# A change to a kernel

A Trainium2 kernel in Tile for eight cores. Each change is traced through the code before it is run; then its result is given, and at the end why.

## The reference

~~~python
import math
import jax, jax.numpy as jnp
from jax import lax
import numpy as np
D_MODEL = 1024
BATCH = 1
SEQ = 1024
DEPTH = 1
D_MIX = D_MODEL
POOL_WINDOWS = (2, 4, 8, 16)
POOL_GROUPS = len(POOL_WINDOWS)
POOL_CH = 64
POOL_WIDTH = POOL_GROUPS * POOL_CH
MAX_WIN = max(POOL_WINDOWS)
HGRN_WIDTH = D_MIX - POOL_WIDTH
HGRN_HEAD_DIM = 128
HGRN_HEADS = HGRN_WIDTH // HGRN_HEAD_DIM
CHUNK = 64
D_FF = 4 * D_MODEL
RMS_EPS = 1e-5
IN_WIDTH = POOL_WIDTH + 4 * HGRN_WIDTH
kernel_name = "hymba_pool_hgrn2_hybrid"
def rms_norm(x, g, eps=RMS_EPS):
    xf = x.astype(jnp.float32)
    y = xf * lax.rsqrt(jnp.mean(xf * xf, axis=-1, keepdims=True) + eps)
    return (y * g.astype(jnp.float32)).astype(x.dtype)
def pool_mixer(u, w, scale):
    B, S, _ = u.shape
    uf = u.astype(jnp.float32)
    c = jnp.cumsum(uf, axis=1)
    cp = jnp.pad(c, ((0, 0), (MAX_WIN, 0), (0, 0)))
    t = jnp.arange(S)
    groups = []
    for gi, win in enumerate(POOL_WINDOWS):
        lo, hi = gi * POOL_CH, (gi + 1) * POOL_CH
        win_sum = c[:, :, lo:hi] - cp[:, MAX_WIN - win:MAX_WIN - win + S, lo:hi]
        cnt = jnp.minimum(t + 1, win).astype(jnp.float32)[None, :, None]
        groups.append(win_sum / cnt - uf[:, :, lo:hi])
    p = jnp.stack(groups, axis=2)
    y = jnp.einsum('bsgc,gcd->bsgd', p, w.astype(jnp.float32)).reshape(B, S, POOL_WIDTH)
    return (y * scale.astype(jnp.float32)).astype(u.dtype)
def _to_chunks(t, B, S):
    return t.reshape(B, S // CHUNK, CHUNK, HGRN_HEADS, HGRN_HEAD_DIM).transpose(1, 0, 3, 2, 4)
def hgrn2_mixer(q_raw, f_raw, i_raw, g_raw, lb, norm_g):
    B, S, _ = q_raw.shape
    z = f_raw.astype(jnp.float32)
    lbf = lb.astype(jnp.float32)
    log_f = jnp.logaddexp(jnp.log(lbf), jnp.log1p(-lbf) + jax.nn.log_sigmoid(z))
    k = (1.0 - lbf) * jax.nn.sigmoid(-z)
    q = jax.nn.silu(q_raw.astype(jnp.float32))
    v = i_raw.astype(jnp.float32)
    qc, kc, vc, fc = (_to_chunks(a, B, S) for a in (q, k, v, log_f))
    causal = jnp.tril(jnp.ones((CHUNK, CHUNK), dtype=bool))[None, None, :, :, None]
    def chunk_step(state, inp):
        qb, kb, vb, lfb = inp
        b = jnp.cumsum(lfb, axis=2)
        diff = jnp.where(causal, b[:, :, :, None, :] - b[:, :, None, :, :], -jnp.inf)
        scores = jnp.einsum('bhtk,bhsk,bhtsk->bhts', qb, kb, jnp.exp(diff))
        o = (jnp.einsum('bhts,bhsv->bhtv', scores, vb)
             + jnp.einsum('bhtk,bhkv->bhtv', qb * jnp.exp(b), state))
        b_last = b[:, :, -1:, :]
        new_state = (jnp.exp(b_last[:, :, 0, :])[..., None] * state
                     + jnp.einsum('bhsk,bhsv->bhkv', kb * jnp.exp(b_last - b), vb))
        return new_state, o
    s0 = jnp.zeros((B, HGRN_HEADS, HGRN_HEAD_DIM, HGRN_HEAD_DIM), jnp.float32)
    _, o = lax.scan(chunk_step, s0, (qc, kc, vc, fc))
    o = o.transpose(1, 0, 3, 2, 4).reshape(B, S, HGRN_HEADS, HGRN_HEAD_DIM)
    o = o * lax.rsqrt(jnp.mean(o * o, axis=-1, keepdims=True) + RMS_EPS)
    o = o.reshape(B, S, HGRN_WIDTH) * norm_g.astype(jnp.float32)
    o = o * jax.nn.silu(g_raw.astype(jnp.float32))
    return o.astype(q_raw.dtype)
def setup_float32(seed: int = 0) -> dict:
    key = jax.random.key(0)
    ks = jax.random.split(key, 12)
    f32 = jnp.float32
    x = jax.random.normal(ks[0], (BATCH, SEQ, D_MODEL), f32)
    norm_mix_g = 1.0 + 0.05 * jax.random.normal(ks[1], (DEPTH, D_MODEL), f32)
    w_in = jax.random.normal(ks[2], (DEPTH, D_MODEL, IN_WIDTH), f32) * D_MODEL ** -0.5
    pool_w = jax.random.normal(ks[3], (DEPTH, POOL_GROUPS, POOL_CH, POOL_CH), f32) * POOL_CH ** -0.5
    pool_scale = 1.0 + 0.1 * jax.random.normal(ks[4], (DEPTH, POOL_WIDTH), f32)
    hgrn_lb_logits = 0.5 * jax.random.normal(ks[5], (DEPTH, HGRN_WIDTH), f32)
    hgrn_norm_g = 1.0 + 0.05 * jax.random.normal(ks[6], (DEPTH, HGRN_WIDTH), f32)
    w_out = jax.random.normal(ks[7], (DEPTH, D_MIX, D_MODEL), f32) * D_MIX ** -0.5
    norm_mlp_g = 1.0 + 0.05 * jax.random.normal(ks[8], (DEPTH, D_MODEL), f32)
    w_up = jax.random.normal(ks[9], (DEPTH, D_MODEL, D_FF), f32) * D_MODEL ** -0.5
    w_down = jax.random.normal(ks[10], (DEPTH, D_FF, D_MODEL), f32) * D_FF ** -0.5
    final_norm_g = 1.0 + 0.05 * jax.random.normal(ks[11], (D_MODEL,), f32)
    return {"x": x, "norm_mix_g": norm_mix_g, "w_in": w_in, "pool_w": pool_w,
            "pool_scale": pool_scale, "hgrn_lb_logits": hgrn_lb_logits,
            "hgrn_norm_g": hgrn_norm_g, "w_out": w_out, "norm_mlp_g": norm_mlp_g,
            "w_up": w_up, "w_down": w_down, "final_norm_g": final_norm_g}
def reference_float32(x, norm_mix_g, w_in, pool_w, pool_scale, hgrn_lb_logits, hgrn_norm_g,
              w_out, norm_mlp_g, w_up, w_down, final_norm_g):
    lb_cum = jnp.cumsum(jax.nn.softmax(hgrn_lb_logits.astype(jnp.float32), axis=0), axis=0)
    lower_bounds = lb_cum - lb_cum[0:1]
    splits = [POOL_WIDTH + j * HGRN_WIDTH for j in range(4)]
    for l in range(DEPTH):
        h = rms_norm(x, norm_mix_g[l])
        u = h @ w_in[l]
        u_pool, q_raw, f_raw, i_raw, g_raw = jnp.split(u, splits, axis=-1)
        y_pool = pool_mixer(u_pool, pool_w[l], pool_scale[l])
        y_hgrn = hgrn2_mixer(q_raw, f_raw, i_raw, g_raw, lower_bounds[l], hgrn_norm_g[l])
        x = x + jnp.concatenate([y_pool, y_hgrn], axis=-1) @ w_out[l]
        h2 = rms_norm(x, norm_mlp_g[l])
        x = x + jnp.square(jax.nn.relu(h2 @ w_up[l])) @ w_down[l]
    return rms_norm(x, final_norm_g)
_drawn_inputs = setup_float32
def setup_float32(seed=0):
    import zlib
    import numpy as np
    out = dict(_drawn_inputs(seed))
    spreads = {}
    factors = {}
    for name, (base, spread) in spreads.items():
        noise = np.random.default_rng([zlib.crc32(name.encode()), seed]).standard_normal(out[name].shape)
        drawn = base * np.exp(spread * noise) if base else spread * noise
        out[name] = __import__('jax').numpy.asarray(drawn.astype(out[name].dtype))
    for name, factor in factors.items():
        out[name] = (out[name] * factor).astype(out[name].dtype)
    return out
def setup_inputs():
    return {k: jnp.asarray(v).astype(jnp.bfloat16) for k, v in setup_float32(0).items()}
def reference(**inputs):
    out = reference_float32(**{k: v.astype(jnp.float32) for k, v in inputs.items()})
    return jax.tree.map(lambda v: v.astype(jnp.bfloat16), out)
~~~

## The kernel

This version passes the check below. Parts that the changes do not touch are left out, as marked.

~~~python
import ml_dtypes
import numpy as np
import concourse.bass as bass
from concourse import mybir
from concourse.libnrt import (
    PhysicalAddress,
    get_dma_mask_from_physical,
    logical_to_physical_core_id,
)
BF = mybir.dt.bfloat16
F32 = mybir.dt.float32
ACT = mybir.ActivationFunctionType
OP = mybir.AluOpType
POOL_ENG = mybir.EngineType.Pool
EPS = 1e-5
def input_shard_spec():
    return {
        "x": (None, ("core_a", "core_b"), None),
        "pool_w": (None, "hbm", None, None),
        "pool_scale": (None, "hbm"),
        "hgrn_norm_g": (None, "hbm"),
        "w_up": (None, None, "hbm"),
        "w_down": (None, None, "hbm"),
    }
def _level_masks():
    s = np.arange(128)[:, None]
    j = np.arange(64)[None, :]
    cols = []
    for l in range(6):
        m = 1 << l
        cols.append((s // (2 * m) == j // m) & (s % (2 * m) < m))
    return np.concatenate(cols + [np.eye(128) > 0], axis=1).astype(ml_dtypes.bfloat16)
def _pool_bands():
    bf = ml_dtypes.bfloat16
    s, t = np.arange(128)[:, None], np.arange(128)[None, :]
    out = np.zeros((8, 128, 576), bf)
    for r in range(8):
        for g in range(2):
            win = ((2, 4), (8, 16))[r % 2][g]
            inside = (s <= t) & (s > t - win)
            cnt = np.minimum(t + 1, win) if r < 2 else np.full_like(t, win)
            first = (inside / cnt - (s == t)).astype(np.float32)
            high = first.astype(bf)
            out[r, :, g * 128 : g * 128 + 128] = high
            out[r, :, 256 + g * 128 : 384 + g * 128] = inside / win - (s == t)
            out[r, :, 512 + g * 16 : 528 + g * 16] = (first - high.astype(np.float32))[:, :16]
            out[r, :, 544 + g * 16 : 560 + g * 16] = ((s - 128 > t - win) / win)[:, :16]
    return out
def _gate(tc, dma, inst, why):
    tc.add_manual_dep(
        dma.ins, inst.ins.name,
        mybir.DependencyInfo(mybir.DependencyClass.Sync, mybir.DependencyReason.DATA), reason=why,
    )
def _peer(arm, rank):
    base = arm.logical - arm.logical % 8
    phys = logical_to_physical_core_id(base + rank, arm.node_id_4, trn_type="TRN2")
    return PhysicalAddress.from_phys(phys), get_dma_mask_from_physical(arm.pa.phys, phys)
def _bits(mask):
    return bin(mask).count("1")
def _low_bits(mask, n):
    picked = [e for e in range(16) if mask >> e & 1][:n]
    assert len(picked) == n
    return sum(1 << e for e in picked)
def kernel(tc, ins, outs):
    nc = tc.nc
# ... lines 66 to 69 left out
    with (
        tc.sbuf_pool(name="wts", bufs=1) as wp,
        tc.sbuf_pool(name="act", bufs=1) as ap,
        tc.sbuf_pool(name="rot", bufs=2) as rp,
        tc.psum_pool(name="psum", bufs=8) as pp,
        tc.manual_schedule(
            engines={mybir.EngineType.PE, mybir.EngineType.Activation, mybir.EngineType.DVE, POOL_ENG}
        ),
    ):
        def bank(shape, dt=F32, name="ps"):
            return pp.tile(shape, dt, name=name, tag="ps")
        warm_in = wp.tile([128, 128], BF, name="warm_in")
        nc.vector.memset(warm_in[:], 1.0)
        def keep_warm(n):
            ps = bank([128, 4, 128], name="warm")
            for _ in range(n):
                nc.tensor.matmul(
                    ps[:], warm_in[:], warm_in[:].unsqueeze(1).broadcast_to([128, 4, 128]), start=True, stop=True
                )
        keep_warm(8)
        xt = ap.tile([128, 2, 1024], BF, name="xt")
        xv = ins["x"][0].rearrange("(t p) d -> p t d", p=128)
        nc.sync.dma_start(out=xt[:, 0], in_=xv[:, 0])
        pid = nc.sync.partition_id()
        ident = wp.tile([128, 128], BF, name="ident_sb")
        nc.scalar.dma_start(out=xt[:, 1], in_=xv[:, 1])
        nc.scalar.preload_act_table_set("sigmoid_and_others")
        nc.scalar.dma_start(out=ident[:], in_=ident_d[:, :])
        gmix = wp.tile([8, 128], BF, name="gmix")
        nc.scalar.dma_start(out=gmix[:], in_=ins["norm_mix_g"].rearrange("o (k p) -> (o k) p", p=128))
        pid_act = nc.scalar.partition_id()
        c_sp = nc.sync.snap(pid & 1)
        o_sp = nc.sync.snap((pid + 1) & 1)
        w_in = wp.tile([128, 8, 1664], BF, name="w_in_sb")
        wv = ins["w_in"][0].rearrange("(k p) c -> p k c", p=128)
        def load_in(dst, base, width):
            nc.sync.dma_start(
                out=w_in[:, :, dst : dst + width], in_=wv[:, :, bass.ds(c_sp * width + base, width)]
            )
        F_, V_, Q_, G_, P_ = 0, 384, 768, 1152, 1536
        for k in (slice(0, 4), slice(4, 8)):
            nc.sync.dma_start(
                out=w_in[:, k, F_ : F_ + 384], in_=wv[:, k, bass.ds(c_sp * 384 + 1024, 384)]
            )
        load_in(Q_, 256, 384)
        load_in(V_, 1792, 384)
        load_in(P_, 0, 128)
        pscale = wp.tile([128, 1], BF, name="pscale")
        nc.sync.dma_start(out=pscale[:], in_=ins["pool_scale"].rearrange("o p -> p o"))
        ghn = wp.tile([128, 3], BF, name="ghn")
        nc.sync.dma_start(out=ghn[:], in_=ins["hgrn_norm_g"].rearrange("o (k p) -> p (o k)", p=128))
        gmlp = wp.tile([128, 4], BF, name="gmlp")
        nc.sync.dma_start(out=gmlp[:], in_=ins["norm_mlp_g"][0, bass.ds(c_sp * 512, 512)].rearrange("(k p) -> p k", p=128))
        load_in(G_, 2560, 384)
        bands = wp.tile([128, 576], BF, name="bands")
        nc.sync.dma_start(out=bands[:], in_=bands_d[bass.ds(pid, 1), :, :].rearrange("o p f -> p (o f)"))
        masks = wp.tile([128, 512], BF, name="masks")
        nc.sync.dma_start(out=masks[:], in_=masks_d[:, :])
        pw = wp.tile([128, 128], BF, name="pw")
        nc.vector.memset(pw[:], 0.0)
        for g in range(2):
            nc.sync.dma_start(out=pw[g * 64 : g * 64 + 64, g * 64 : g * 64 + 64], in_=ins["pool_w"][0, g])
        eps = wp.tile([128, 1], F32, name="eps")
        nc.vector.memset(eps[:], EPS)
        mhalf = wp.tile([128, 1], F32, name="mhalf")
        nc.vector.memset(mhalf[:], -0.5)
        ones = wp.tile([128, 128], BF, name="ones")
        nc.vector.memset(ones[:], 1.0)
        got = ap.tile([128, 3, 388], BF, name="got")
        halo = ap.tile([128, 128], BF, name="halo")
        nc.gpsimd.memset(got[:, :, 0:384], 0.0)
        nc.gpsimd.memset(got[:, :, 384:388], 1.0)
        nc.gpsimd.memset(halo[:], 0.0)
        yT = [ap.tile([128, 4, 128], BF, name=f"yT{t}") for t in range(2)]
        yTo = [ap.tile([128, 4, 128], BF, name=f"yTo{t}") for t in range(2)]
        h2To = [ap.tile([128, 4, 128], BF, name=f"h2To{t}") for t in range(2)]
        sro = ap.tile([128, 2], F32, name="sro")
        aTo = [[ap.tile([128, 8, 128], BF, name=f"aTo{t}{i}") for i in range(2)] for t in range(2)]
        sqo = [ap.tile([128, 1], F32, name=f"sqo{i}") for i in range(3)]
        fin = [ap.tile([128, 4, 2, 512], BF, name=f"fin{t}") for t in range(2)]
        yos = [ap.tile([128, 512], BF, name=f"yo{t}") for t in range(2)]
        shared = [got, halo, *yTo, *h2To, sro, *aTo[0], *aTo[1], *sqo, *fin]
        shared = [b[:] for b in shared]
        collective = tc.collective(replica_groups=[list(range(8))], shared_outs=shared, sems=15)
        cc = collective.__enter__()
        (s_state, s_halo, s_y0, s_y1, s_h0, s_h1, s_r, s_a0, s_a1, s_q0, s_q1, s_q2, s_f0, s_f1, s_f2) = cc.sems
        xo = wp.tile([128, 2, 512], BF, name="xo")
        nc.sync.dma_start(
            out=xo[:], in_=ins["x"][0, :, bass.ds(c_sp * 512, 512)].rearrange("(t p) d -> p t d", p=128)
        )
        w_out = [wp.tile([128, 4, 512], BF, name=f"w_out{i}") for i in range(2)]
        w_up = [wp.tile([128, 4, 2048], BF, name=f"w_up{i}") for i in range(2)]
        w_down = [wp.tile([128, 16, 512], BF, name="w_down0"), None]
        for i, r in enumerate((c_sp, o_sp)):
            own = bass.ds(c_sp * 512, 512)
            nc.sync.dma_start(out=w_out[i][:, 0], in_=ins["w_out"][0, bass.ds(r * 128, 128), own])
            nc.sync.dma_start(
                out=w_out[i][:, 1:4],
                in_=ins["w_out"][0, bass.ds(r * 384 + 256, 384), own].rearrange("(k p) n -> p k n", p=128),
            )
        gfin = wp.tile([128, 512], BF, name="gfin")
        def load_up(i, q, after, width=512):
            cols = slice(int(q * 512), int(q * 512) + width)
            dma = nc.sync.dma_start(
                out=w_up[i][:, :, cols],
                in_=ins["w_up"][0, bass.ds((c_sp, o_sp)[i] * 512, 512), cols].rearrange("(k p) c -> p k c", p=128),
            )
            if after is not None:
                _gate(tc, dma, after, "exchange first")
        def load_down(half, h, after):
            dma = nc.sync.dma_start(
                out=w_down[half][:, h * 8 : h * 8 + 8],
                in_=ins["w_down"][0, bass.ds((c_sp, o_sp)[half] * 2048 + h * 1024, 1024), :].rearrange(
                    "(k p) n -> p k n", p=128
                ),
            )
            _gate(tc, dma, after, "exchange first")
        def sum_sq(src, junk, on_act, ss):
            if on_act:
                nc.scalar.activation(junk, src, ACT.Square, scale=1.0 / 32, accum_out=ss)
            else:
                nc.vector.scalar_tensor_tensor(junk, src, 1.0 / 1024, src, OP.mult, OP.mult, accum_out=ss)
        def rstd_start(s2, add):
            rs = rp.tile([128, 1], F32, name="rs")
            add.tensor_scalar(rs[:], s2[:, 0:1], s2[:, 1:2], EPS, OP.add, OP.add)
            nc.gpsimd.tensor_tensor(rs[:], rs[:], mhalf[:], OP.pow)
            return rs
        def rstd_act(s2):
            rs = rp.tile([128, 1], F32, name="rs")
            nc.scalar.activation(rs[:], s2[:, 1:2], ACT.Ln, bias=s2[:, 2:3])
            nc.scalar.activation(rs[:], rs[:], ACT.Exp, scale=-0.5)
            return rs
        def transpose_in(hn, gain, dst, between=None):
            ps = [bank([128, 3, 128], BF) for _ in range(3)]
            for k in range(8):
                j = (0, 0, 0, 1, 1, 2, 2, 2)[k]
                nc.tensor.transpose(ps[j][:, k - (0, 3, 5)[j]], hn[:, k * 128 : k * 128 + 128], ident[:])
            for k in (slice(0, 3), slice(3, 5)):
                if k.start and between is not None:
                    between()
                n = k.stop - k.start
                nc.vector.tensor_tensor(
                    dst[:, k], ps[k.start // 3][:, :n], gain[:, k].unsqueeze(2).broadcast_to([128, n, 128]), OP.mult
                )
            for k in range(5, 8):
                nc.scalar.activation(dst[:, k], ps[2][:, k - 5], ACT.Copy, scale=gain[:, k : k + 1])
        mix = tc.sbuf_pool(name="mix", bufs=1)
        mp = mix.__enter__()
        gmix32 = wp.tile([128, 8], F32, name="gmix32")
        gmlp32 = wp.tile([128, 4], F32, name="gmlp32")
        pscale32 = wp.tile([128, 1], F32, name="pscale32")
        hT = mp.tile([128, 8, 256], BF, name="hT")
        hns, rss = [], []
        for t in range(2):
            hn = rp.tile([128, 1024], BF, name="hn")
            s2 = rp.tile([128, 2], F32, name="s2")
            sum_sq(xt[:, t, 0:512], hn[:, 0:512], True, s2[:, 0:1])
            sum_sq(xt[:, t, 512:1024], hn[:, 512:1024], False, s2[:, 1:2])
            hns.append(hn)
            rss.append(rstd_start(s2, nc.gpsimd if t else nc.vector))
        ps = bank([128, 8], BF, name="gT")
        nc.tensor.transpose(ps[:], gmix[:], ident[0:8, 0:8])
        nc.scalar.copy(gmix32[:], ps[:])
        keep_warm(1)
        ghn32 = wp.tile([128, 3], F32, name="ghn32")
        nc.vector.tensor_scalar(hns[0][:, 0:512], xt[:, 0, 0:512], rss[0][:], None, OP.mult)
        nc.scalar.activation(hns[0][:, 512:1024], xt[:, 0, 512:1024], ACT.Copy, scale=rss[0][:])
        transpose_in(
            hns[0], gmix32, hT[:, :, 0:128],
            lambda: nc.vector.tensor_scalar(hns[1][:], xt[:, 1], rss[1][:], None, OP.mult),
        )
        def proj_T(off):
            ps = bank([128, 256])
            for k in range(8):
                nc.tensor.matmul(
                    ps[:], w_in[:, k, off : off + 128], hT[:, k], start=(k == 0), stop=(k == 7)
                )
            return ps
        T0 = mp.tile([128, 3, 256], F32, name="T0")
        T0b = mp.tile([128, 3, 256], BF, name="T0b")
        K0 = mp.tile([128, 3, 256], BF, name="K0")
        qr = mp.tile([128, 3, 256], BF, name="qr")
        Q0 = mp.tile([128, 3, 256], BF, name="Q0")
        V = mp.tile([128, 2, 384], BF, name="V")
        G1 = mp.tile([128, 3, 256], BF, name="G1")
        def proj_tok(ps, t, off, width):
            for k in range(8):
                nc.tensor.matmul(
                    ps, hT[:, k, t * 128 : t * 128 + 128], w_in[:, k, off : off + width],
                    start=(k == 0), stop=(k == 7),
                )
        def blocks(x, m, heads=slice(0, 3)):
            return x[:, heads].rearrange("p h t -> p (h t)").rearrange("p (b two m) -> p b two m", two=2, m=m)
        A6 = mp.tile([128, 6, 64], BF, name="A6")
        nc.gpsimd.memset(A6[64:128], 0.0)
        Ts = [mp.tile([128, 3, 256 >> l], F32, name=f"T{l}") if l else T0 for l in range(8)]
        Ks = [mp.tile([128, 3, 256], BF, name=f"K{l}") if l else K0 for l in range(8)]
        Qs = [mp.tile([128, 3, 256], BF, name=f"Q{l}") if l else Q0 for l in range(8)]
        T7 = Ts[7]
        def pair_up(l, eng, heads=slice(0, 3)):
            Tl = blocks(Ts[l], 1, heads)
            eng.tensor_tensor(
                Ts[l + 1][:, heads].rearrange("p h t -> p (h t)"), Tl[:, :, 0, 0], Tl[:, :, 1, 0], OP.mult
            )
        def climb(X, l, side, copy, heads=slice(0, 3)):
            m = 1 << l
            src, dst, Tl = blocks(X[l], m, heads), blocks(X[l + 1], m, heads), blocks(Ts[l], 1, heads)
            nb = src.shape[1]
            copy(dst[:, :, 1 - side], src[:, :, 1 - side])
            nc.vector.tensor_tensor(
                dst[:, :, side], src[:, :, side], Tl[:, :, 1 - side].broadcast_to([128, nb, m]), OP.mult
            )
        act_copy, pool_copy = nc.scalar.copy, nc.gpsimd.tensor_copy
        psF = [bank([128, 256]) for h in range(3)]
        def forget(t, h, k):
            nc.tensor.matmul(
                psF[h][:, t * 128 : t * 128 + 128], w_in[:, k, F_ + h * 128 : F_ + h * 128 + 128],
                hT[:, k, t * 128 : t * 128 + 128], start=(k == 0), stop=(k == 4),
            )
# ... lines 289 to 296 left out
        for h in range(3):
            one = slice(h, h + 1)
            nc.scalar.activation(T0[:, h], psF[h][:], ACT.Sigmoid)
            nc.scalar.activation(K0[:, h], psF[h][:], ACT.Sigmoid, scale=-1.0)
            climb(Ks, 0, 0, pool_copy, one)
            pair_up(0, nc.vector, one)
            pair_up(1, nc.gpsimd, one)
            climb(Ks, 1, 0, pool_copy, one)
        for h in range(3):
            nc.scalar.activation(T0b[:, h], psF[h][:], ACT.Sigmoid)
        nc.scalar.preload_act_table_set("silu_and_others")
        pair_up(2, nc.gpsimd)
        climb(Ks, 2, 0, pool_copy)
        for l in range(3, 7):
            pair_up(l, nc.gpsimd)
        psQ = [proj_T(Q_ + h * 128) for h in range(3)]
        for h in range(3):
            nc.scalar.activation(qr[:, h], psQ[h][:], ACT.Silu)
        climb(Ks, 3, 0, act_copy)
        nc.vector.tensor_tensor(Q0[:], qr[:], T0b[:], OP.mult)
        psV = [bank([128, 384]) for t in range(2)]
        for t in range(2):
            proj_tok(psV[t][:], t, V_, 384)
        pay = ap.tile([128, 516], BF, name="pay")
        u_tok = [mp.tile([128, 128], BF, name="u_tok0")[:], pay[:, 388:516]]
# ... lines 322 to 332 left out
        dT = mp.tile([128, 3, 128], BF, name="dT")
        nc.gpsimd.tensor_tensor(
            dT[:], ident[:].unsqueeze(1).broadcast_to([128, 3, 128]),
            T7[:, :, 1:2].broadcast_to([128, 3, 128]), OP.mult,
        )
        nc.gpsimd.tensor_tensor(pay[:, 384:387], T7[:, :, 0], T7[:, :, 1], OP.mult)
        nc.gpsimd.memset(pay[:, 387:388], 0.0)
        climb(Qs, 3, 1, pool_copy)
        for t in range(2):
            nc.scalar.copy(u_tok[t], psP[:, t])
        KT = mp.tile([128, 6, 128], BF, name="KT")
# ... lines 344 to 348 left out
        U = [None, None]
        U0 = mp.tile([128, 3, 128], BF, name="U0")
        A = [[mp.tile([128, 512], BF, name=f"A{h}{c}") for c in range(2)] for h in range(3)]
        sc = [[None, None] for _ in range(3)]
        def chunk_state(c, h, stop):
            nc.tensor.matmul(
                U[c][:, h], KT[:, c * 3 + h], V[:, c, h * 128 : h * 128 + 128], start=True, stop=stop
            )
        def gate_proj(h):
            ps = proj_T(G_ + h * 128)
            nc.scalar.activation(G1[:, h], ps[:], ACT.Silu)
            if h == 1:
                for g in range(2):
                    nc.scalar.activation(G1[:, g], G1[:, g], ACT.Copy, scale=ghn32[:, g : g + 1])
# ... lines 363 to 375 left out
        def masked(h, c):
            nc.vector.tensor_tensor(A[h][c][:], sc[h][c][:], masks[:], OP.mult)
        psG0 = bank([128, 256])
        def gate0(ks):
            for k in ks:
                nc.tensor.matmul(psG0[:], w_in[:, k, G_ : G_ + 128], hT[:, k], start=(k == 0), stop=(k == 7))
# ... lines 382 to 388 left out
        for arm in tc.SwitchCoreId([POOL_ENG], n=512):
# ... lines 390 to 406 left out
        for arm in tc.SwitchCoreId([POOL_ENG], n=512):
# ... lines 408 to 423 left out
        def load_up_half(i, q, after):
            load_up(i, q, after, 256)
        def after_send(loads):
            sent = nc.gpsimd.memset(rp.tile([1, 1], F32, name="sent")[:], 0.0)
            for load, *args in loads:
                load(*args, sent)
        after_send([(load_up, 0, 0), (load_up, 0, 1), (load_up, 0, 2), (load_up_half, 0, 3)])
        Q8 = mp.tile([128, 3, 128], BF, name="Q8")
# ... lines 432 to 443 left out
        raw = mp.tile([128, 512], BF, name="raw")
# ... lines 445 to 449 left out
        for arm in tc.SwitchCoreId([POOL_ENG], n=512):
            before = arm.logical % 8 // 2
            if before:
                cc.wait_inc(s_state, 4 * before, acquire=[got[:]])
                cc.wait_inc(s_halo, 4, acquire=[halo[:]])
        wj = mp.tile([128, 2, 3], F32, name="wj")
        nc.gpsimd.tensor_copy(wj[:], got[:, 1:3, 384:387])
# ... lines 457 to 474 left out
        pT = mp.tile([128, 256], BF, name="pT")
        part = mp.tile([128, 3, 128], F32, name="state_part")
        S0 = mp.tile([128, 3, 128], BF, name="S0")
# ... lines 478 to 504 left out
        def chunk_state_out(c):
            ps = po[c]
            for h in range(3):
# ... lines 508 to 511 left out
                nc.tensor.matmul(
                    ps[:, h], S0[:, h], Q8[:, h] if c else Qs[7][:, h, 0:128],
                    start=False, stop=True, skip_group_check=True,
                )
            sq = mp.tile([128, 3, 128], BF, name=f"sq{c}")
            nc.scalar.activation(sq[:], ps[:], ACT.Square)
            sqs.append(sq)
        def chunk_norm(c):
            pn = bank([128, 3, 128])
            nc.tensor.matmul(pn[:], ones[:], sqs[c][:], start=True, stop=True)
            rs = mp.tile([128, 3, 128], F32, name=f"rso{c}")
            nc.scalar.activation(rs[:], pn[:], ACT.Ln, scale=1.0 / 128, bias=eps[:])
            rso.append(rs)
        def chunk_rstd(c):
            nc.scalar.activation(rso[c][:], rso[c][:], ACT.Exp, scale=-0.5)
        def chunk_gate(c):
            tok = slice(c * 128, c * 128 + 128)
            og = mp.tile([128, 3, 128], F32, name=f"og{c}")
            nc.vector.tensor_tensor(og[:], po[c][:], G1[:, :, tok], OP.mult)
            ogs.append(og)
        def chunk_y(c):
            nc.vector.tensor_tensor(yT[c][:, 1:4], ogs[c][:], rso[c][:], OP.mult)
        def pair_send(src, dst, sem):
            for arm in tc.SwitchCoreId([POOL_ENG], n=512):
                pa, mask = _peer(arm, (arm.logical % 8) ^ 1)
                assert mask == 0xFFFF
                cc.remote_dma(dst, src, remote_sem=sem, pid=pa.pnc, routing_id=pa.rid, dma_engine_mask=mask)
        po.append(bank([128, 3, 128]))
        chunk_out(0, range(3))
        po.append(bank([128, 3, 128]))
        chunk_state_out(0)
        chunk_out(1, (0,))
        for g in range(2):
            rows, ch = slice(g * 64, g * 64 + 64), slice(g * 64, g * 64 + 64)
            nc.tensor.matmul(
                psB[rows, 0:16], halo[96:128, ch], bands[96:128, 544 + g * 16 : 560 + g * 16],
                start=False, stop=True, skip_group_check=True,
            )
# ... lines 550 to 556 left out
        def pool_y(t):
            nc.vector.tensor_scalar(
                yT[t][:, 0], psY[:, t * 128 : t * 128 + 128], pscale32[:], None, OP.mult
            )
        pool_y(0)
        chunk_out(1, (2,))
        chunk_state_out(1)
        chunk_y(0)
        pair_send(yT[0][:], yTo[0][:], s_y0)
        pool_y(1)
        chunk_gate(1)
        halves = (slice(0, 256), slice(256, 512))
        opss = [[bank([128, 256]) for n in range(2)] for t in range(2)]
        def add_x(t):
            for n in range(2):
                nc.tensor.matmul(
                    opss[t][n][:], ident[:], xo[:, t, halves[n]], start=True, stop=False, skip_group_check=True
                )
        def out_proj(t, i):
            src = (yT, yTo)[i][t]
            for n in range(2):
                for k in range(4):
                    nc.tensor.matmul(
                        opss[t][n][:], src[:, k], w_out[i][:, k, halves[n]],
                        start=False, stop=(i == 1 and k == 3), skip_group_check=True,
                    )
        add_x(0)
# ... lines 584 to 587 left out
        chunk_y(1)
        pair_send(yT[1][:], yTo[1][:], s_y1)
        mix.__exit__(None, None, None)
        late = tc.sbuf_pool(name="late", bufs=1, reuse_waits="tile")
        lp = late.__enter__()
        w_down[1] = lp.tile([128, 16, 512], BF, name="w_down1")
        x1b = [lp.tile([128, 512], BF, name=f"x1b{t}") for t in range(2)]
        h2T = [lp.tile([128, 4, 128], BF, name=f"h2T{t}") for t in range(2)]
        aT = [[lp.tile([128, 8, 128], BF, name=f"aT{t}{i}") for i in range(2)] for t in range(2)]
        x1 = [lp.tile([128, 512], F32, name=f"x1_{t}") for t in range(2)]
        x2 = [lp.tile([128, 512], F32, name=f"x2_{t}") for t in range(2)]
        x2g = [lp.tile([128, 512], F32, name=f"x2g{t}") for t in range(2)]
        junk = lp.tile([128, 512], BF, name="junk")
        ssx = lp.tile([128, 2, 2], F32, name="ssx")
        def residual(t):
            nc.vector.tensor_copy(x1b[t][:, halves[0]], opss[t][0][:])
            nc.scalar.copy(x1b[t][:, halves[1]], opss[t][1][:])
        def residual_T(t):
            ps = [bank([128, 2, 128], BF) for n in range(2)]
            for k in range(4):
                nc.tensor.transpose(ps[k // 2][:, k % 2], x1b[t][:, k * 128 : k * 128 + 128], ident[:])
            nc.vector.tensor_tensor(
                h2T[t][:, 0:2], ps[0][:], gmlp32[:, 0:2].unsqueeze(2).broadcast_to([128, 2, 128]), OP.mult
            )
            for k in (2, 3):
                nc.scalar.activation(h2T[t][:, k], ps[1][:, k - 2], ACT.Copy, scale=gmlp32[:, k : k + 1])
            pair_send(h2T[t][:], h2To[t][:], (s_h0, s_h1)[t])
        def keep_x1(t):
            for n in range(2):
                nc.scalar.activation(
                    junk[:, halves[n]], opss[t][n][:], ACT.Square, scale=1.0 / 32, accum_out=ssx[:, t, n : n + 1]
                )
                nc.vector.tensor_copy(x1[t][:, halves[n]], opss[t][n][:])
        def up(ps, t, g, i):
            for q in range(4):
                f = g * 4 + q
                for k in range(4):
                    nc.tensor.matmul(
                        ps[:, q], w_up[i][:, k, f * 128 : f * 128 + 128], (h2T, h2To)[i][t][:, k],
                        start=(i == 0 and q == 0 and k == 0), stop=(i == 1 and q == 3 and k == 3),
                        skip_group_check=True,
                    )
        def up_bank():
            return bank([128, 4, 128], name="up")
        def relu_sq(t, g, ps):
            r = rp.tile([128, 4, 128], F32, name="r", bufs=2)
            nc.scalar.activation(r[:], ps[:], ACT.Relu)
            g2 = g % 2 * 4
            nc.vector.tensor_tensor(aT[t][g // 2][:, g2 : g2 + 4], r[:], r[:], OP.mult)
            if g % 2:
                pair_send(aT[t][g // 2][:], aTo[t][g // 2][:], (s_a0, s_a1)[t])
        def up_all(t, g):
            ps = up_bank()
            for i in range(2):
                up(ps, t, g, i)
            relu_sq(t, g, ps)
        after_send([(load_up_half, 0, 3.5), (load_up, 1, 0)])
        cc.wait_inc(s_y0, 16, acquire=[yTo[0][:]])
        cc.wait_inc(s_y1, 16, acquire=[yTo[1][:]])
        out_proj(0, 1)
        residual(0)
# ... lines 649 to 659 left out
        sr = lp.tile([128, 2], F32, name="sr")
        nc.vector.tensor_tensor(sr[:], ssx[:, :, 0], ssx[:, :, 1], OP.add)
        for g in (1, 2, 3):
            pss.append(up_bank())
            up(pss[g], 0, g, 0)
        cc.wait_inc(s_h0, 16, acquire=[h2To[0][:]])
        pair_send(sr[:], sro[:], s_r)
        cc.wait_inc(s_h1, 16, acquire=[h2To[1][:]])
        for g in range(4):
            up(pss[g], 0, g, 1)
            relu_sq(0, g, pss[g])
            if g == 1:
                after_send([(load_down, 0, 1)])
        after_send([(load_down, 1, 0), (load_down, 1, 1)])
        nc.sync.dma_start(
            out=gfin[:], in_=ins["final_norm_g"][bass.ds(c_sp * 512, 512)].unsqueeze(0).broadcast_to([128, 512])
        )
        for g in range(3):
            up_all(1, g)
        cc.wait_inc(s_r, 16, acquire=[sro[:]])
        ms = lp.tile([128, 2], F32, name="ms")
        r2 = lp.tile([128, 2], F32, name="r2")
        r2s = lp.tile([128, 1], F32, name="r2s")
        nc.vector.scalar_tensor_tensor(ms[:], sr[:], EPS, sro[:], OP.add, OP.add)
        nc.vector.reciprocal(r2[:], ms[:])
        nc.vector.tensor_scalar(r2s[:], r2[:, 1:2], 1.0 / 32, None, OP.mult)
        cc.wait_inc(s_a0, 32, acquire=[b[:] for b in aTo[0]])
        most, rest = slice(0, 256), slice(256, 512)
        x1r = [lp.tile([128, 256], BF, name=f"x1r{i}") for i in range(2)]
        nc.vector.tensor_scalar(x1r[0][:], x1[1][:, rest], ms[:, 1:2], None, OP.mult)
        nc.vector.scalar_tensor_tensor(x1r[1][:], x1[1][:, rest], ms[:, 1:2], x1r[0][:], OP.mult, OP.subtract)
        def down(ps, t, cols, i, first=None):
            if first is not None:
                for n in range(2):
                    nc.tensor.matmul(ps[:], ident[:], first[n][:], start=(n == 0), stop=False, skip_group_check=True)
            for q in range(2):
                for k in range(8):
                    nc.tensor.matmul(
                        ps[:], (aT, aTo)[i][t][q][:, k], w_down[i][:, q * 8 + k, cols],
                        start=(first is None and i == 0 and q == 0 and k == 0),
                        stop=(i == 1 and q == 1 and k == 7), skip_group_check=True,
                    )
        def add_x1(t, ps, cols):
            nc.vector.scalar_tensor_tensor(
                x2[t][:, cols], ps[:], r2[:, t : t + 1], x1[t][:, cols], OP.mult, OP.add
            )
        def times_gain(t, cols):
            nc.vector.tensor_tensor(x2g[t][:, cols], x2[t][:, cols], gfin[:, cols], OP.mult)
        def to_rank0(t, near, far):
            for arm in tc.SwitchCoreId([POOL_ENG], n=512):
                me = arm.logical % 8
                if me:
                    pa, mask = _peer(arm, 0)
                    cc.remote_dma(
                        fin[t][:, me // 2, me % 2], yos[t][:], remote_sem=near if me < 4 else far,
                        pid=pa.pnc, routing_id=pa.rid, dma_engine_mask=mask,
                    )
        def final_rstd(last, bias):
            rs = rp.tile([128, 1], F32, name="rs")
            nc.scalar.activation(rs[:], last, ACT.Ln, bias=bias)
            nc.scalar.activation(rs[:], rs[:], ACT.Exp, scale=-0.5)
            return rs
        full = slice(0, 512)
        ss = [rp.tile([128, 1], F32, name=f"ss{i}", bufs=1) for i in range(3)]
        sb = [rp.tile([128, 1], F32, name=f"sb{i}", bufs=1) for i in range(3)]
        ps = bank([128, 512])
        for i in range(2):
            down(ps, 0, full, i)
        add_x1(0, ps, full)
        sum_sq(x2[0][:], junk[:], True, ss[0][:])
        pair_send(ss[0][:], sqo[0][:], s_q0)
        nc.vector.tensor_scalar(sb[0][:], ss[0][:], EPS, None, OP.add)
        times_gain(0, full)
        up_all(1, 3)
        cc.wait_inc(s_q0, 16, acquire=[sqo[0][:]])
        rs0 = final_rstd(sqo[0][:], sb[0][:])
        nc.vector.tensor_scalar(yos[0][:], x2g[0][:], rs0[:], None, OP.mult)
        to_rank0(0, s_f0, s_f0)
        cc.wait_inc(s_a1, 32, acquire=[b[:] for b in aTo[1]])
        ps = bank([128, 256])
        psr = bank([128, 256])
        down(ps, 1, most, 0)
        down(psr, 1, rest, 0, x1r)
        down(ps, 1, most, 1)
        add_x1(1, ps, most)
        sum_sq(x2[1][:, most], junk[:, most], True, ss[1][:])
        pair_send(ss[1][:], sqo[1][:], s_q1)
        times_gain(1, most)
        cc.wait_inc(s_q1, 16, acquire=[sqo[1][:]])
        nc.vector.tensor_scalar(sb[1][:], ss[1][:], sqo[1][:], EPS, OP.add, OP.add)
        down(psr, 1, rest, 1)
        nc.scalar.activation(junk[:, rest], psr[:], ACT.Square, scale=r2s[:], accum_out=ss[2][:])
        pair_send(ss[2][:], sqo[2][:], s_q2)
        sums_sent = nc.gpsimd.memset(rp.tile([1, 1], F32, name="sent")[:], 0.0)
        nc.vector.tensor_scalar(sb[2][:], ss[2][:], sb[1][:], None, OP.add)
        nc.vector.scalar_tensor_tensor(x2g[1][:, rest], psr[:], r2[:, 1:2], gfin[:, rest], OP.mult, OP.mult)
        cc.wait_inc(s_q2, 16, acquire=[sqo[2][:]])
        rs1 = final_rstd(sqo[2][:], sb[2][:])
        nc.vector.tensor_scalar(yos[1][:, 0:320], x2g[1][:, 0:320], rs1[:], None, OP.mult)
        nc.scalar.activation(yos[1][:, 320:512], x2g[1][:, 320:512], ACT.Copy, scale=rs1[:])
        to_rank0(1, s_f1, s_f2)
        for arm in tc.SwitchCoreId([POOL_ENG], n=512):
            if arm.logical % 8 == 0:
                cc.wait_inc(s_f0, 80, acquire=[fin[0][:]])
                cc.wait_inc(s_f1, 48, acquire=[fin[1][:, 0:2]])
                cc.wait_inc(s_f2, 32, acquire=[fin[1][:, 2:4]])
        collective.__exit__(None, None, None)
        late.__exit__(None, None, None)
        ov = out[0].rearrange("(g t p) d -> p g t d", g=4, t=2)
        def write(dst, src):
            return nc.sync.dma_start(out=dst, in_=src, cond=(pid == 0))
        nc.scalar.dma_start(
            out=ov[:, 2:4, 1], in_=fin[1][:, 2:4].rearrange("p g a b -> p g (a b)"), cond=(pid_act == 0)
        )
        for t in range(2):
            write(ov[:, 0, t, 0:512], yos[t][:])
            write(ov[:, 0, t, 512:1024], fin[t][:, 0, 1])
            for gs in (slice(1, 2), slice(2, 4))[: 2 - t]:
                dma = write(ov[:, gs, t], fin[t][:, gs].rearrange("p g a b -> p g (a b)"))
                if t == 0 and gs.start == 2:
                    _gate(tc, dma, sums_sent, "the last sums first")
~~~

## The check

Each version is built for the chip and then run in the instruction-level simulator with its race detector on. The run must end, and the outputs must be finite and agree with the reference within bounds. A version can fail by a data race, a semaphore race, a deadlock, NaN or inf, wrong values, a read of memory that it has not written, or a refusal by the build. The simulator fills memory that was never written with NaN and refuses most reads of bytes that still belong to an earlier tile. Tile gives a tile its slot at its first write; tiles of one tag take their slots in the order in which the code first writes them, while other ready work may be reordered; a deadlock over slots is found when the kernel is built. The race detector takes semaphore waits and drains, with what follows from them, as order. Queue order serves between TensorE's matmuls and transposes, except in the row-tile case below; on another engine it does not order a compute instruction's write after an earlier compute instruction's read, whatever the distance. It also counts as data races, when nothing orders them, two engines on one PSUM bank and 32-partition quadrant, reads included; two matmuls from different row tiles of one tiling mode into one bank and quadrant; and two Pool instructions in which different Q7 cores both read or both write the same 16 partitions, the cores being counted from each operand's start partition. A wait on an engine's compute instruction covers its earlier compute instructions. Most reads of SBUF or PSUM bytes last written under another tensor's name are refused, padding included.

## Change 1, to the kernel above

~~~diff
--- before.py
+++ after.py
@@ -146,13 +146,19 @@
         sro = ap.tile([128, 2], F32, name="sro")
         aTo = [[ap.tile([128, 8, 128], BF, name=f"aTo{t}{i}") for i in range(2)] for t in range(2)]
         sqo = [ap.tile([128, 1], F32, name=f"sqo{i}") for i in range(3)]
-        fin = [ap.tile([128, 4, 2, 512], BF, name=f"fin{t}") for t in range(2)]
-        yos = [ap.tile([128, 512], BF, name=f"yo{t}") for t in range(2)]
-        shared = [got, halo, *yTo, *h2To, sro, *aTo[0], *aTo[1], *sqo, *fin]
+        fin0 = ap.tile([128, 4, 2, 512], BF, name="fin0")
+        fin1 = ap.tile([128, 4, 2, 256], BF, name="fin1")
+        fin2 = ap.tile([128, 4, 2, 129], F32, name="fin2")
+        nc.gpsimd.memset(fin1[:], 0.0)
+        nc.gpsimd.memset(fin2[:, :, :, 128:129], 0.0)
+        yos0 = ap.tile([128, 512], BF, name="yos0")
+        early = ap.tile([128, 256], BF, name="early")
+        final = ap.tile([128, 129], F32, name="final")
+        shared = [got, halo, *yTo, *h2To, sro, *aTo[0], *aTo[1], *sqo, fin0, fin1, fin2]
         shared = [b[:] for b in shared]
-        collective = tc.collective(replica_groups=[list(range(8))], shared_outs=shared, sems=15)
+        collective = tc.collective(replica_groups=[list(range(8))], shared_outs=shared, sems=16)
         cc = collective.__enter__()
-        (s_state, s_halo, s_y0, s_y1, s_h0, s_h1, s_r, s_a0, s_a1, s_q0, s_q1, s_q2, s_f0, s_f1, s_f2) = cc.sems
+        (s_state, s_halo, s_y0, s_y1, s_h0, s_h1, s_r, s_a0, s_a1, s_q0, s_q1, s_q2, s_e, s_f0, s_f1, s_f2) = cc.sems
         xo = wp.tile([128, 2, 512], BF, name="xo")
         nc.sync.dma_start(
             out=xo[:], in_=ins["x"][0, :, bass.ds(c_sp * 512, 512)].rearrange("(t p) d -> p t d", p=128)
@@ -705,20 +711,44 @@
             )
         def times_gain(t, cols):
             nc.vector.tensor_tensor(x2g[t][:, cols], x2[t][:, cols], gfin[:, cols], OP.mult)
-        def to_rank0(t, near, far):
+        def to_rank0(dst, src, near, far):
             for arm in tc.SwitchCoreId([POOL_ENG], n=512):
                 me = arm.logical % 8
                 if me:
                     pa, mask = _peer(arm, 0)
                     cc.remote_dma(
-                        fin[t][:, me // 2, me % 2], yos[t][:], remote_sem=near if me < 4 else far,
+                        dst[:, me // 2, me % 2], src[:], remote_sem=near if me < 4 else far,
                         pid=pa.pnc, routing_id=pa.rid, dma_engine_mask=mask,
                     )
-        def final_rstd(last, bias):
-            rs = rp.tile([128, 1], F32, name="rs")
-            nc.scalar.activation(rs[:], last, ACT.Ln, bias=bias)
-            nc.scalar.activation(rs[:], rs[:], ACT.Exp, scale=-0.5)
-            return rs
+        def early_to_rank0():
+            for arm in tc.SwitchCoreId([POOL_ENG], n=512):
+                me = arm.logical % 8
+                pa, mask = _peer(arm, me ^ 1)
+                pa0, mask0 = _peer(arm, 0)
+                far = me >= 4
+                mine = _low_bits(mask & ~mask0 if far else mask, 4)
+                sends = [
+                    bass.RemoteDMATransfer(
+                        dma_engine_mask=mine, srcs=[ss[1][:]],
+                        dsts=[bass.Dst(sqo[1][:], rid=pa.rid, pnc=pa.pnc, write_sem=s_q1.sem)],
+                        alu_op=bass.HOSTGEN_ALU_COPY,
+                    )
+                ]
+                if me:
+                    sends.append(
+                        bass.RemoteDMATransfer(
+                            dma_engine_mask=_low_bits(mask0 & ~mine, 8 if far else 12), srcs=[early[:]],
+                            dsts=[
+                                bass.Dst(fin1[:, me // 2, me % 2], rid=pa0.rid, pnc=pa0.pnc, write_sem=s_e.sem)
+                            ],
+                            alu_op=bass.HOSTGEN_ALU_COPY,
+                        )
+                    )
+                cc.remote_dma_fused(sends)
+        def final_rstd(last, bias, rs):
+            ln = rp.tile([128, 1], F32, name="rs")
+            nc.scalar.activation(ln[:], last, ACT.Ln, bias=bias)
+            nc.scalar.activation(rs, ln[:], ACT.Exp, scale=-0.5)
         full = slice(0, 512)
         ss = [rp.tile([128, 1], F32, name=f"ss{i}", bufs=1) for i in range(3)]
         sb = [rp.tile([128, 1], F32, name=f"sb{i}", bufs=1) for i in range(3)]
@@ -732,9 +762,10 @@
         times_gain(0, full)
         up_all(1, 3)
         cc.wait_inc(s_q0, 16, acquire=[sqo[0][:]])
-        rs0 = final_rstd(sqo[0][:], sb[0][:])
-        nc.vector.tensor_scalar(yos[0][:], x2g[0][:], rs0[:], None, OP.mult)
-        to_rank0(0, s_f0, s_f0)
+        rs0 = rp.tile([128, 1], F32, name="rs0", bufs=1)
+        final_rstd(sqo[0][:], sb[0][:], rs0[:])
+        nc.vector.tensor_scalar(yos0[:], x2g[0][:], rs0[:], None, OP.mult)
+        to_rank0(fin0, yos0, s_f0, s_f0)
         cc.wait_inc(s_a1, 32, acquire=[b[:] for b in aTo[1]])
         ps = bank([128, 256])
         psr = bank([128, 256])
@@ -743,9 +774,9 @@
         down(ps, 1, most, 1)
         add_x1(1, ps, most)
         sum_sq(x2[1][:, most], junk[:, most], True, ss[1][:])
-        pair_send(ss[1][:], sqo[1][:], s_q1)
-        times_gain(1, most)
-        cc.wait_inc(s_q1, 16, acquire=[sqo[1][:]])
+        nc.vector.tensor_tensor(early[:], x2[1][:, most], gfin[:, most], OP.mult)
+        early_to_rank0()
+        cc.wait_inc(s_q1, 4, acquire=[sqo[1][:]])
         nc.vector.tensor_scalar(sb[1][:], ss[1][:], sqo[1][:], EPS, OP.add, OP.add)
         down(psr, 1, rest, 1)
         nc.scalar.activation(junk[:, rest], psr[:], ACT.Square, scale=r2s[:], accum_out=ss[2][:])
@@ -754,27 +785,44 @@
         nc.vector.tensor_scalar(sb[2][:], ss[2][:], sb[1][:], None, OP.add)
         nc.vector.scalar_tensor_tensor(x2g[1][:, rest], psr[:], r2[:, 1:2], gfin[:, rest], OP.mult, OP.mult)
         cc.wait_inc(s_q2, 16, acquire=[sqo[2][:]])
-        rs1 = final_rstd(sqo[2][:], sb[2][:])
-        nc.vector.tensor_scalar(yos[1][:, 0:320], x2g[1][:, 0:320], rs1[:], None, OP.mult)
-        nc.scalar.activation(yos[1][:, 320:512], x2g[1][:, 320:512], ACT.Copy, scale=rs1[:])
-        to_rank0(1, s_f1, s_f2)
+        rs1 = final[:, 128:129]
+        final_rstd(sqo[2][:], sb[2][:], rs1)
+        nc.vector.tensor_scalar(final[:, 0:128].bitcast(BF), x2g[1][:, rest], rs1, None, OP.mult)
+        to_rank0(fin2, final, s_f1, s_f2)
+        nc.vector.tensor_scalar(fin2[:, 0, 0, 0:128].bitcast(BF), x2g[1][:, rest], rs1, None, OP.mult)
+        nc.scalar.activation(fin1[:, 0, 0], early[:], ACT.Copy, scale=rs1)
         for arm in tc.SwitchCoreId([POOL_ENG], n=512):
             if arm.logical % 8 == 0:
-                cc.wait_inc(s_f0, 80, acquire=[fin[0][:]])
-                cc.wait_inc(s_f1, 48, acquire=[fin[1][:, 0:2]])
-                cc.wait_inc(s_f2, 32, acquire=[fin[1][:, 2:4]])
+                cc.wait_inc(s_f0, 80, acquire=[fin0[:]])
+                cc.wait_inc(s_e, 68, acquire=[fin1[:]])
+                cc.wait_inc(s_f1, 48, acquire=[fin2[:, 0:2]])
+                cc.wait_inc(s_f2, 32, acquire=[fin2[:, 2:4]])
         collective.__exit__(None, None, None)
         late.__exit__(None, None, None)
         ov = out[0].rearrange("(g t p) d -> p g t d", g=4, t=2)
         def write(dst, src):
             return nc.sync.dma_start(out=dst, in_=src, cond=(pid == 0))
-        nc.scalar.dma_start(
-            out=ov[:, 2:4, 1], in_=fin[1][:, 2:4].rearrange("p g a b -> p g (a b)"), cond=(pid_act == 0)
-        )
-        for t in range(2):
-            write(ov[:, 0, t, 0:512], yos[t][:])
-            write(ov[:, 0, t, 512:1024], fin[t][:, 0, 1])
-            for gs in (slice(1, 2), slice(2, 4))[: 2 - t]:
-                dma = write(ov[:, gs, t], fin[t][:, gs].rearrange("p g a b -> p g (a b)"))
-                if t == 0 and gs.start == 2:
-                    _gate(tc, dma, sums_sent, "the last sums first")
+        def write_tile1(dma_start, cols, src, cond):
+            gs, c = cols
+            for a in range(2):
+                dma_start(
+                    out=ov[:, gs, 1, a * 512 + c.start : a * 512 + c.stop], in_=src[:, gs, a], cond=cond
+                )
+        write(ov[:, 0, 0, 0:512], yos0[:])
+        write(ov[:, 0, 0, 512:1024], fin0[:, 0, 1])
+        for gs in (slice(1, 2), slice(2, 4)):
+            dma = write(ov[:, gs, 0], fin0[:, gs].rearrange("p g a b -> p g (a b)"))
+            if gs.start == 2:
+                _gate(tc, dma, sums_sent, "the last sums first")
+        fin2b = fin2[:, :, :, 0:128].bitcast(BF)
+        near, far = slice(0, 2), slice(2, 4)
+        write_tile1(nc.sync.dma_start, (near, rest), fin2b, pid == 0)
+        write_tile1(nc.scalar.dma_start, (far, rest), fin2b, pid_act == 0)
+        for g, c in ((0, 1), (1, 0), (1, 1), (2, 0), (2, 1), (3, 0), (3, 1)):
+            rs = fin2[:, g, c, 128:129]
+            if g == 3:
+                nc.scalar.activation(fin1[:, g, c], fin1[:, g, c], ACT.Copy, scale=rs)
+            else:
+                nc.vector.tensor_scalar(fin1[:, g, c], fin1[:, g, c], rs, None, OP.mult)
+        write_tile1(nc.sync.dma_start, (near, most), fin1, pid == 0)
+        write_tile1(nc.scalar.dma_start, (far, most), fin1, pid_act == 0)
~~~

### Trace

1. The hunks, in order.
 - Buffers: `fin[0]` becomes `fin0`. `fin[1]` is split into `fin1` [128,4,2,256] BF and `fin2` [128,4,2,129] F32, with Pool memsets of `fin1` and of column 128 of `fin2`. `yos` becomes `yos0`, `early`, `final`. Collective semaphores go from 15 to 16 with `s_e`.
 - `to_rank0` takes dst and src. `early_to_rank0` is new and fuses a send on `s_q1` with one on `s_e`. `final_rstd` writes a caller's AP.
 - Tile 0's tail gets `rs0` and `fin0`/`yos0`.
 - Tile 1's first half goes to `early`, and the `s_q1` wait drops from 16 to 4.
 - The tail writes `final`, `fin2[:,0,0]` and `fin1[:,0,0]`. Rank 0 waits on `s_e` for 68, then scales `fin1` and stores tile 1 by column halves.

2. Space. Before: 2×8192 + 2×1024 = 18432 bytes per partition. After: 8192 + 4096 + 4×2×129×4 = 4128, plus 1024 + 512 + 516 = 18468. The growth is 36 bytes plus padding and one small `rs0`. The total cannot be formed from the printed lines, and the growth is small. One more semaphore, out of the 256 on the core, of which some are reserved, is a small demand.

3. Engine masks: are they consistent? The old waits fix the widths: `s_f0` at 80 is 3 near peers × 16 + 4 far peers × 8, so `mask0` has 16 bits for me 1–3 and 8 bits for me 4–7. `pair_send` asserts that the pair mask is 0xFFFF.
 - me = 1: `mine` = engines 0–3, `mask0 & ~mine` has 12 bits, 12 are asked for.
 - me = 4: `mask & ~mask0` has 8 bits and 4 are taken; `mask0 & ~mine` keeps 8, and 8 are asked for.
 - me = 7 is like 4. No `_low_bits` assertion trips, and the two transfers of one fused send never share an engine.
 - me = 0: `_peer(arm, 0)` now asks for a mask from the core to itself, which the old code never did. `mask0` is not used there, because `far` is false and `if me:` is skipped. Whether the helper accepts equal cores is not printed.

4. Counts. Each core sends to its pair partner on `mine`, 4 engines whether near or far, so each gets 4 on `s_q1`, matching `cc.wait_inc(s_q1, 4, ...)`. For `s_e`: me 1, 2, 3 give 36 and me 4–7 give 32, together 68, the value waited for. `s_f1` gets 3×16 = 48 and `s_f2` gets 4×8 = 32. The DMA page of the Trainium skill warns that a partial count does not say which bytes landed. Every wait here takes the whole sum its semaphore can get, so no other subset of increments meets it. A semaphore race finds no footing.

5. Does 128 partitions on 12 engines lose rows? 128/12 is not whole. The skill's rule for choosing k concerns DMAs whose engines the generator picks; this transfer names its mask. The skill does not say how a remote transfer with an explicit mask divides rows. The printed lines show no divisibility check, only `_low_bits`' own assertion. This stays a residual risk of refusal.

6. First writes of the new memory. `fin1` is wholly zeroed before the collective opens, as is column 128 of `fin2`. On rank 0, slots (0,1) to (3,1) of both get remote data. Slot (0,0) gets `fin1[:, 0, 0]` from ACT and `fin2[:, 0, 0, 0:128]` from DVE, while its column 128 keeps the zero and is not in the scaling list. On ranks 1–7 the unconditional scaling loop reads zeros times zeros, finite and written. `fin2` columns 0:128 of their other slots stay unwritten, but only stores with `cond=(pid == 0)` or `(pid_act == 0)` read them. No NaN appears.

7. Could a peer's write to `fin1` pass rank 0's memset? The buffers are in `shared`, handed to `tc.collective` after the memsets, and the ready protocol covers shared outputs. `got` and `halo` follow the same form: memset, enter, remote write, `wait_inc` with acquire. The memset line stands before `collective.__enter__()`, which closes it as far as the printed code shows.

8. Local writes against remote ones on rank 0. ACT writes `fin1[:, 0, 0]` while peers may write slots with `me // 2, me % 2` other than (0,0). Those bytes are disjoint: slot stride 512 bytes in `fin1`, 516 in `fin2`. The later scaling of `fin1` depends on `cc.wait_inc(s_e, 68, acquire=[fin1[:]])`, and its scalars depend on the acquires of `fin2[:, 0:2]` and `fin2[:, 2:4]`. Tile orders in-place readers and writers and the stores that follow. The stores of `fin2b` read columns 0:128 while the scaling on DVE and ACT reads column 128, so neither of these two writes what the other reads.

9. Source lifetime. `early` is read by the send and later by ACT, never rewritten. `final` is filled by Exp (column 128) and DVE (columns 0:128), and the send's source `src[:]` covers both, so Tile holds it for both. `ss[1]` has `bufs=1` and its own name, and is not rewritten.

10. `x2g[1][:, most]` is no longer written: is it still read? The old `yos[1]` readers are gone; the remaining ones take `x2g[1][:, rest]`, written by the `psr` instruction. Nothing unwritten is read.

11. Operands. `final[:, 0:128].bitcast(BF)` is [128,256], matching `x2g[1][:, rest]`. `fin2[:, :, :, 0:128].bitcast(BF)` keeps a contiguous last dim, with slot stride 258 bf16. Scalars are fp32 [128,1] columns, 4-byte aligned because 129×4 = 516. DVE inputs all start at partition 0. As fp32 words the packed pairs take their exponent from a finite bf16, so they are not NaN. Pool only memsets SBUF and issues sends; no PSUM access is added.

12. Values. For me = 5, the slot is (2,1): `early` carries x2·gain for columns 0:256 of that half, and `final` carries columns 256:512 already scaled plus that core's fp32 rstd. Rank 0 multiplies `fin1[:, 2, 1]` by `fin2[:, 2, 1, 128:129]`, same rows, same core. It stores to `ov[:, 2:4, 1, 512:768]` for a = 1, and `rest` goes to 768:1024. Both halves of all four groups are stored once. The first half is now rounded to bf16 twice, below about 2^-8 relative, comparable with the output's own rounding. `sb[1]` and `sb[2]` are computed as before.

13. Deadlock? Each core sends its `ss[1]` before it waits for `s_q1`. Rank 0's wait for `s_e` comes after its own sends, and every peer's `early` send precedes that peer's `s_q1` wait. On ACT, the far `rest` store precedes the scaling of g = 3 and needs only `s_f2`. The last far `most` store needs DVE's g = 2 writes, and DVE waits on nothing behind that store. `final_rstd` uses one two-deep `rs` slot per call, released after Exp. No cycle results. The `sums_sent` gate on the far `fin0` store is unchanged.

14. Weighing. Counts, slots, first writes and stores agree. The riskiest new access is rank 0's in-place scaling of `fin1` after remote writes; `cc.wait_inc(s_e, 68, acquire=[fin1[:]])` closes it. What remains is the builder's view of a 12-engine mask, the self-mask lookup at me = 0, and the fused API, whose other uses, if any, are in left-out lines. The forecast is a pass, with a build refusal as the likeliest alternative.

Verdict before the run: it passes the check (chance of passing: 77 in 100).

### Result

The version passed the check.

## Why change 1 passed

A near version produced NaN or inf:

~~~text
concourse.bass_interp.WorkerFailure: Worker process crashed during simulation: 5 (exit code 1), 6 (exit code 1)
Worker 5 raised bass_rust.NonfiniteError: final_184 has 1 nan elements, 0.0030281007751937986%
(The other workers' errors are in this exception's `raised`, and on stderr.)
~~~

From that version to this one (the hunks that bear on the fault; 2 others are left out):

~~~diff
--- before.py
+++ after.py
@@ -149,10 +149,10 @@
         fin0 = ap.tile([128, 4, 2, 512], BF, name="fin0")
         fin1 = ap.tile([128, 4, 2, 256], BF, name="fin1")
-        fin2 = ap.tile([128, 4, 2, 258], BF, name="fin2")
+        fin2 = ap.tile([128, 4, 2, 129], F32, name="fin2")
         nc.gpsimd.memset(fin1[:], 0.0)
-        nc.gpsimd.memset(fin2[:, :, :, 256:258], 0.0)
+        nc.gpsimd.memset(fin2[:, :, :, 128:129], 0.0)
         yos0 = ap.tile([128, 512], BF, name="yos0")
         early = ap.tile([128, 256], BF, name="early")
-        final = ap.tile([128, 258], BF, name="final")
+        final = ap.tile([128, 129], F32, name="final")
         shared = [got, halo, *yTo, *h2To, sro, *aTo[0], *aTo[1], *sqo, fin0, fin1, fin2]
         shared = [b[:] for b in shared]
@@ -786,9 +786,9 @@
         nc.vector.scalar_tensor_tensor(x2g[1][:, rest], psr[:], r2[:, 1:2], gfin[:, rest], OP.mult, OP.mult)
         cc.wait_inc(s_q2, 16, acquire=[sqo[2][:]])
-        rs1 = final[:, 256:258].bitcast(F32)
+        rs1 = final[:, 128:129]
         final_rstd(sqo[2][:], sb[2][:], rs1)
-        nc.vector.tensor_scalar(final[:, 0:256], x2g[1][:, rest], rs1, None, OP.mult)
+        nc.vector.tensor_scalar(final[:, 0:128].bitcast(BF), x2g[1][:, rest], rs1, None, OP.mult)
         to_rank0(fin2, final, s_f1, s_f2)
-        nc.vector.tensor_scalar(fin2[:, 0, 0, 0:256], x2g[1][:, rest], rs1, None, OP.mult)
+        nc.vector.tensor_scalar(fin2[:, 0, 0, 0:128].bitcast(BF), x2g[1][:, rest], rs1, None, OP.mult)
         nc.scalar.activation(fin1[:, 0, 0], early[:], ACT.Copy, scale=rs1)
         for arm in tc.SwitchCoreId([POOL_ENG], n=512):
~~~

The easiest place to break is the tile that carries two dtypes in one send: 256 bf16 results and one fp32 rstd. `final` is `[128, 129]` F32, so `rs1 = final[:, 128:129]` is a true fp32 word. The bf16 results enter through `final[:, 0:128].bitcast(BF)`. Read as fp32, each packed pair takes its whole exponent from the upper bf16, so a finite bf16 gives a finite word.

The near version held the same bytes as `[128, 258]` BF and wrote the rstd through `final[:, 256:258].bitcast(F32)`. The low 16 bits of an fp32 are arbitrary mantissa bits. Read as bf16, they are NaN when the eight exponent bits are ones and the seven fraction bits are not all zero.

The message fits: 128 × 258 = 33024 elements, and 1/33024 is 0.0030281 %, one element of `final_184`. It names no column; a low half in column 256 is likely, with the send as the access, since `final_rstd` only writes the rstd, through the F32 bitcast. The simulator tests most operands that an instruction or a DMA reads, in the dtype of the view through which it is read; the send reads `src[:]` without a bitcast, so here that is the declared BF. The bytes are intended, so that failure would likely be harmless on a chip; not run there.

The order on `fin1` is kept by `cc.wait_inc(s_e, 68, acquire=[fin1[:]])`: 36 + 32 = 68.

The trace in hindsight. The forecast was right. Step 11 decided it: "As fp32 words the packed pairs take their exponent from a finite bf16, so they are not NaN" is exactly what the near version lacked, though the trace did not rank this as the riskiest place.

Step 12 is false where it puts a value "rounded to bf16 twice" at "below about 2^-8 relative": bf16 has 8 significant bits, so one rounding is up to 2^-8 and two up to about 2^-7. The pass shows that this fits the bounds.

The byte totals, 12-engine and 8-engine counts, and sums 68, 48, 32 recount correctly. The result settles the doubts of steps 3, 5 and 14: the self-lookup, 12-engine mask and fused send build. Step 7 rested partly on an inferred ready protocol.

To carry over. When a change packs fp32 and bf16 values into one tile for a single send, check what each word becomes in the dtype of the view through which it is read: finite bf16 pairs read as fp32 stay finite, while an fp32 low half read as bf16 can be NaN to the simulator.
